# A change to a kernel

A Trainium2 kernel in raw Bass. Each change is traced through the code before it is run; then its result is given, and at the end why.

## The inputs

From the reference program:

~~~python
D_MODEL = 1024
BATCH = 1
SEQ = 1024
DEPTH = 1
N_META = 16
EPS = 1e-6
MLA_HEADS = 8
Q_LORA_RANK = 384
KV_LORA_RANK = 256
QK_NOPE_DIM = 128
QK_ROPE_DIM = 64
V_HEAD_DIM = 128
MLA_WIDTH = MLA_HEADS * V_HEAD_DIM
ROPE_THETA = 10000.0
Q_BLOCK = 128
HGRN_KEY_DIM = 128
HGRN_HEADS = D_MODEL // HGRN_KEY_DIM
HGRN_VAL_DIM = D_MODEL // HGRN_HEADS
HGRN_K_WIDTH = HGRN_HEADS * HGRN_KEY_DIM
HGRN_V_WIDTH = HGRN_HEADS * HGRN_VAL_DIM
CHUNK = 64
SUB_CHUNK = 16
N_SUB = CHUNK // SUB_CHUNK
HGRN_PAD = CHUNK - N_META
D_FF = -(-8 * D_MODEL // (3 * 256)) * 256
IN_SIZES = [Q_LORA_RANK, KV_LORA_RANK, QK_ROPE_DIM,
            HGRN_K_WIDTH, HGRN_K_WIDTH, HGRN_K_WIDTH, HGRN_V_WIDTH, HGRN_V_WIDTH,
            D_MODEL, D_MODEL]
IN_WIDTH = int(sum(IN_SIZES))
IN_SPLIT = [int(v) for v in np.cumsum(IN_SIZES)[:-1]]
kernel_name = "hybrid_mla_hgrn2_gated_encoder"
_drawn_inputs = setup_inputs
def setup_inputs(seed: int = 0) -> dict:
    key = jax.random.key(seed)
    ks = jax.random.split(key, 20)
    f32 = jnp.float32
    nrm = lambda k, shape, fan_in: jax.random.normal(k, shape, f32) * fan_in ** -0.5
    gain = lambda k, shape: 1.0 + 0.02 * jax.random.normal(k, shape, f32)
    return {
        "x": jax.random.normal(ks[0], (BATCH, SEQ, D_MODEL), f32),
        "meta_tokens": jax.random.normal(ks[1], (N_META, D_MODEL), f32),
        "g_mix_pre": gain(ks[2], (DEPTH, D_MODEL)),
        "w_in": nrm(ks[3], (DEPTH, D_MODEL, IN_WIDTH), D_MODEL),
        "g_cq": gain(ks[4], (DEPTH, Q_LORA_RANK)),
        "g_ckv": gain(ks[5], (DEPTH, KV_LORA_RANK)),
        "w_uq": nrm(ks[6], (DEPTH, Q_LORA_RANK, MLA_HEADS * (QK_NOPE_DIM + QK_ROPE_DIM)), Q_LORA_RANK),
        "w_ukv": nrm(ks[7], (DEPTH, KV_LORA_RANK, MLA_HEADS * (QK_NOPE_DIM + V_HEAD_DIM)), KV_LORA_RANK),
        "lb_logits": 0.1 * jax.random.normal(ks[8], (DEPTH + 1, 2, HGRN_K_WIDTH), f32),
        "g_hgrn": gain(ks[9], (DEPTH, HGRN_VAL_DIM)),
        "w_o": nrm(ks[10], (DEPTH, D_MODEL, D_MODEL), D_MODEL),
        "g_mix_post": gain(ks[11], (DEPTH, D_MODEL)),
        "g_ffn_pre": gain(ks[12], (DEPTH, D_MODEL)),
        "w_gate": nrm(ks[13], (DEPTH, D_MODEL, D_FF), D_MODEL),
        "w_up": nrm(ks[14], (DEPTH, D_MODEL, D_FF), D_MODEL),
        "w_down": nrm(ks[15], (DEPTH, D_FF, D_MODEL), D_FF),
        "g_ffn_post": gain(ks[16], (DEPTH, D_MODEL)),
    }
def setup_inputs(seed=0):
    import zlib
    import numpy as np
    out = dict(_drawn_inputs(seed))
    spreads = {}
    factors = {'meta_tokens': 2.798,
     'g_cq': 8.0,
     'g_ckv': 8.0,
     'lb_logits': 22.475,
     'g_hgrn': 25.128,
     'g_mix_post': 3.428,
     'g_ffn_pre': 3.474,
     'g_ffn_post': 17.473}
    for name, (base, spread) in spreads.items():
        noise = np.random.default_rng([zlib.crc32(name.encode()), seed]).standard_normal(out[name].shape)
        drawn = base * np.exp(spread * noise) if base else spread * noise
        out[name] = __import__('jax').numpy.asarray(drawn.astype(out[name].dtype))
    for name, factor in factors.items():
        out[name] = (out[name] * factor).astype(out[name].dtype)
    return out
~~~

## The kernel

This version passes the check below. Parts that the changes do not touch are left out, as marked.

~~~python
from contextlib import ExitStack
import numpy as np
import concourse.bass as bass
from concourse import mybir
F32 = mybir.dt.float32
F32R = mybir.dt.float32r
U32 = mybir.dt.uint32
ACT = mybir.ActivationFunctionType
ALU = mybir.AluOpType
AX = mybir.AxisListType
P = 128
D = 1024
SEQ = 1024
META = 16
L = SEQ + META
# ... lines 16 to 19 left out
KT = D // P
HEADS = 8
Q_RANK, KV_RANK, ROPE = 384, 256, 64
QT, KVT = Q_RANK // P, KV_RANK // P
SM_SCALE = (P + ROPE) ** -0.5
D_FF = 2816
FT = D_FF // P
CH = 128
# ... lines 28 to 30 left out
HALF = 512
GC = HALF // CH
TT = SEQ // P
CHUNKS2 = [(0, HALF), (HALF, HALF)]
CHUNKS3 = [(0, 384), (384, 384), (768, 272)]
IN_HGRN = ["ff", "fb", "q", "hg", "gh", "ga"]
class At:
    def __init__(self, base, j=None, step=1):
        self.base, self.j, self.step = base, j, step
# ... lines 40 to 42 left out
    def index(self):
        return self.base if self.j is None else self.j * self.step + self.base
class Signal:
    def __init__(self, sem, per):
        self.sem, self.per = sem, per
    def wait(self, eng, at, k, lag=0):
# ... lines 49 to 51 left out
        assert at.j is not None or n > 0
        eng.wait_ge(self.sem, n)
def three(pe, out, wh, wl, xh, xl, start, stop):
    pe.matmul(out, wh, xh, start=start, stop=False)
# ... lines 56 to 64 stand in the diff
        return [x[:].rearrange("p (k m) -> p k m", k=KT) for x in (self.raw, self.hi, self.lo)]
    def of_blocks(self):
        return (*self.blocks(), self.sem_in, self.hi_done, self.lo_done)
    def blocks(self):
        return [[x[:, i * KT * P:(i + 1) * KT * P].rearrange("p (k m) -> p k m", k=KT) for i in range(2)]
                for x in (self.raw, self.hi, self.lo)]
    def halves_of_second(self):
        return [[x[:, KT * P + i * HALF:KT * P + (i + 1) * HALF] for i in range(2)]
                for x in (self.raw, self.hi, self.lo)]
def normalize_and_values(nc, t, hn_hi, hn_lo, weights):
    with ExitStack() as c:
        def sb(name, shape, dt=F32):
            return c.enter_context(nc.sbuf_tensor(name, shape, dt))
        X = sb("X", [P, KT, L])
        square = [t.raw[:, i * L:(i + 1) * L] for i in range(4)]
        square_sum, rs = t.raw[:, 4 * L:5 * L], t.raw[:, 5 * L:6 * L]
# ... lines 81 to 187 left out
                def normed_hi(tile):
                    act.wait_ge(scaled, tile + 1)
                    act.copy(hn_hi[:, :, tokens(tile)], X[:, :, tokens(tile)]).then_inc(hn_hi_done, 1)
# ... lines 191 to 354 left out
FWD, BWD = 0, 1
LATENTS = [("ckv", 0), ("cq", 0), ("cq", 1), ("cq", 2), ("ckv", 1), ("kr", 0)]
class Projections:
    def __init__(self, chunks, banks):
        self.chunks, self.banks = chunks, banks
        self.after = [sum(len(x) for x in chunks[:s + 1]) for s in range(6)]
# ... lines 361 to 392 left out
        def sb(name, shape, dt=F32):
            return c.enter_context(nc.sbuf_tensor(name, shape, dt))
        w_raw, w_hi, w_lo, w_in, w_hi_done, w_lo_done = weights.of_blocks()
        raw = {n: t.raw[:, s * L:s * L + (L if n == "ff" else SEQ)] for s, n in enumerate(IN_HGRN)}
        cum, sub, key = ([sb(f"{n}_f", [P, LP])[:, 0:L], sb(f"{n}_b", [P, SEQ])[:]] for n in ("cum", "sub", "key"))
        q, gate = sb("q", [P, SEQ]), sb("gate", [P, SEQ])
# ... lines 399 to 441 left out
        GROUPS = [(FWD, 0), (BWD, 0), (FWD, 1), (BWD, 1)]
        STATE_AFTER = [1, 5, 8, 12, 15]
        def place(dd, name, g=0):
# ... lines 445 to 452 left out
                def load(p, s):
                    w_hi_done.wait(sp, p, s - 1)
                    w_lo_done.wait(sp, p, s - 1)
                    sp.dma_start(w_raw[s % 2][:], dram_block(t.d["w_hgrn"], p.index() * 6 + s)
                                 ).then_inc(w_in[s % 2].sem, 16)
# ... lines 458 to 541 left out
                def weight_hi(p, s):
                    w_in[s % 2].wait(act, p, 16 * (s // 2 + 1))
                    proj_done.wait(act, p, projections(p).after[s - 2] if s >= 2 else 0)
                    act.copy(w_hi[s % 2][:], w_raw[s % 2][:]).then_inc(w_hi_done.sem, 1)
# ... lines 546 to 837 left out
class Latents:
    def __init__(self, t, weights, memory, semaphores):
        def sb(name, shape, dt=F32):
            return memory.enter_context(t.nc.sbuf_tensor(name, shape, dt))
        def signal(name, per):
            return Signal(semaphores.enter_context(t.nc.semaphore(name)), per)
        self.mixed_first = sb("mixed_first", [P, KT, HALF])
        with ExitStack() as place:
            self.mixed_parts = {x: place.enter_context(t.nc.sbuf_tensor(f"mixed_first_{x}", [P, KT, HALF], F32R))
                                for x in ("hi", "lo")}
        self.parts = {(n, x): sb(f"{n}_{x}", [P, k, w], F32R)
                      for n, k, w in (("cq", QT, SEQ), ("ckv", KVT, LK)) for x in ("hi", "lo")}
        self.kr = sb("kr_pair", [P, LP], F32R)
        self.table = sb("rope_table", [P, LP])[:, 0:L]
        self.values_out = [semaphores.enter_context(t.nc.semaphore(f"mv_out{i}")) for i in range(2)]
        self.weights = (*(x[0] for x in weights.blocks()),
                        signal("aw_in", 16), signal("aw_hi_done", 1), signal("aw_lo_done", 1))
def latents(nc, t, lat):
    with ExitStack() as c:
        def sb(name, shape, dt=F32):
            return c.enter_context(nc.sbuf_tensor(name, shape, dt))
        stage = [sb(f"mv_stage{i}", [P, HALF]) for i in range(2)]
        w_raw = [sb(f"lw_raw{i}", [P, KVT, HALF]) for i in range(2)]
        w_hi = [sb(f"lw_hi{i}", [P, KVT, HALF], F32R) for i in range(2)]
        w_lo = [sb(f"lw_lo{i}", [P, KVT, HALF], F32R) for i in range(2)]
        aw_raw, aw_hi, aw_lo, aw_in, aw_hi_done, aw_lo_done = lat.weights
        TILES = [("ckv", 0), ("ckv", 1), ("cq", 0), ("cq", 1), ("cq", 2)]
        width = {"ckv": L, "cq": SEQ, "kr": L}
        chunks = {"ckv": CHUNKS3, "cq": CHUNKS2}
        raw = {x: t.raw[:, s * L:s * L + width[x[0]]] for s, x in enumerate(LATENTS)}
        square = {x: sb(f"l_square_{x[0]}{x[1]}", [P, width[x[0]]]) for x in TILES}
        rs = {n: sb(f"rs_{n}", [P, width[n]]) for n in ("ckv", "cq")}
        hi, lo = ({n: lat.parts[n, x] for n in ("ckv", "cq")} for x in ("hi", "lo"))
# ... lines 871 to 875 left out
        w_hi_done, w_lo_done = sem("lw_hi_done"), sem("lw_lo_done")
# ... lines 877 to 910 left out
                def weight_hi(b):
                    act.wait_ge(w_in[b], 16)
                    act.copy(w_hi[b][:], w_raw[b][:]).then_inc(w_hi_done, 1)
# ... lines 914 to 1000 left out
def attention_heads(nc, t, weights, lat, used):
    with ExitStack() as c:
        def sb(name, shape, dt=F32):
            return c.enter_context(nc.sbuf_tensor(name, shape, dt))
# ... lines 1005 to 1010 left out
        w_raw, w_hi, w_lo, w_in, w_hi_done, w_lo_done = lat.weights
# ... lines 1012 to 1016 left out
        TILES, QS = TT + 1, HALF // P
# ... lines 1018 to 1030 left out
        s_bank = [c.enter_context(nc.psum_tensor(f"a_scores{i}", [P, 2 * HALF], F32)) for i in range(2)]
        bank = [c.enter_context(nc.psum_tensor(f"a_bank{i}", [P, HALF], F32)) for i in range(4)]
        tail_bank, turn_bank, o_bank = bank[0], bank[1:3], bank[3]
        first, second = s_bank[0][:, 0:HALF], s_bank[0][:, HALF:2 * HALF]
        PIECES = [("k", 2 * QT, KVT, ckv, a, w, out) for (a, w), out in zip(KEYS, (first, second, tail_bank[:]))]
# ... lines 1036 to 1116 left out
                    pool.tensor_tensor(v["lo", par][:], v_raw, v["hi", par][:].bitcast(F32), ALU.subtract
                                       ).then_inc(v_lo_done.sem, 1)
# ... lines 1119 to 1144 left out
                        act.copy(k_nope["hi", par][:, key_at(a, w)], src[:, 0:w]).then_inc(piece_hi.sem, 1)
# ... lines 1146 to 1149 left out
                    act.copy(q_nope["hi", half][:], src).then_inc(piece_hi.sem, 1)
                def fold_high(p, half):
                    fold_done.wait(act, p, half + 1)
                    act.copy(q_rope["hi", half][:], o_bank[:]).then_inc(fold_hi.sem, 1)
# ... lines 1154 to 1157 left out
                    act.copy(v["hi", par][:], v_raw).then_inc(v_hi_done.sem, 1)
# ... lines 1159 to 1217 left out
                        dve.tensor_tensor(k_nope["lo", par][:, key_at(a, w)], src[:, 0:w],
                                          k_nope["hi", par][:, key_at(a, w)].bitcast(F32),
                                          ALU.subtract).then_inc(piece_read.sem, 1)
# ... lines 1221 to 1223 left out
                        dve.tensor_tensor(q_nope["lo", half][:], src, q_nope["hi", half][:].bitcast(F32),
                                          ALU.subtract).then_inc(piece_read.sem, 1)
# ... lines 1226 to 1232 left out
                    dve.tensor_tensor(q_rope["lo", half][0:ROPE, :], o_bank[0:ROPE, :],
                                      q_rope["hi", half][0:ROPE, :].bitcast(F32), ALU.subtract
                                      ).then_inc(fold_lo.sem, 1)
# ... lines 1236 to 1272 left out
                    dve.tensor_tensor(lat.mixed_parts["lo"][:, k, :], lat.mixed_first[:, k, :],
                                      lat.mixed_parts["hi"][:, k, :].bitcast(F32), ALU.subtract).then_inc(first_lo, 1)
# ... lines 1275 to 1425 left out
def output_and_ffn(nc, t, weights, mixed_first, mixed_out):
    with ExitStack() as c:
        def sb(name, shape, dt=F32):
            return c.enter_context(nc.sbuf_tensor(name, shape, dt))
        def shared(*tensors):
            with ExitStack() as place:
                return [place.enter_context(nc.sbuf_tensor(n, shape, dt)) for n, shape, dt in tensors]
        MP_ = KT // 2
# ... lines 1434 to 1441 stand in the diff
        in_first = {x: sb(f"ffn_in0_{x}", [P, KT, HALF], F32R) for x in ("hi", "lo")}
        silu, prod = sb("silu", [P, HALF]), sb("prod", [P, HALF])
        first_squares, squares_out = shared(("h_squares", [P, FT - 2 * KT, HALF], F32), ("o_squares", [P, 2, HALF], F32))
        raw_up, combos = sb("raw_up", [P, 2, KT, P]), sb("combos", [P, 4, MP_, P])
        sb("to_row_again", [P, 192])
        up_space, _, sq_sum, gate_space = shared(
            ("up_blocks", [P, MP_, HALF], F32), ("of_second", [P, 3, HALF], F32), ("square_sum", [P, HALF], F32),
            ("gate_blocks", [P, MP_, HALF], F32))
        in_second = {x: sb(f"ffn_in1_{x}", [P, KT, HALF], F32R) for x in ("hi", "lo")}
        x_res, h_first, h_second, squares, y_sum, h_sum, rs, rs2 = shared(
# ... lines 1452 to 1460 stand in the diff
        mixed_raw = x_res
        h = [h_first, h_second]
        square = [squares_out[:, i, :] for i in range(2)]
        ring = [squares[:, i, :] for i in range(2)]
        h_square = [first_squares[:, m, :] for m in range(FT - 2 * KT)] + ring
        out_sum_bank, h_sum_bank, gate_bank, up_bank = bank[2], bank[3], bank[4], bank[5]
        ffn_in = [in_first, in_second]
        K1, K2 = slice(0, MP_), slice(MP_, KT)
        T1, T2, T3, T4 = range(4)
        t_raw = {T1: n[0][:, K1, :], T2: n[1][:, K2, :], T3: n[1][:, K1, :], T4: n[0][:, K2, :]}
        operand = [{x: in_first[x][:, K1, :] for x in in_first}, {x: t_parts[x][:, T2] for x in t_parts},
                   {x: in_first[x][:, K2, :] for x in in_first}, {x: t_parts[x][:, T1] for x in t_parts},
                   {x: t_parts[x][:, T3] for x in t_parts}, {x: in_second[x][:, K2, :] for x in in_second},
                   {x: t_parts[x][:, T4] for x in t_parts}]
# ... lines 1475 to 1492 stand in the diff
        w_hi_done, w_lo_done, w_used = sem("fw_hi_done"), sem("fw_lo_done"), sem("fw_used")
        OUT_BLOCKS = 2 * KT
        TILES = 2 * DIRECT
        DOWN = OUT_BLOCKS + 2 * TILES
        BLOCKS = DOWN + 6 * KT
# ... lines 1498 to 1508 left out
        combined, set_hi_done, set_lo_done, product = (sem(n) for n in ("combined", "set_hi_done", "set_lo_done",
                                                                        "product"))
        p1_copied, taken = sem("p1_copied"), sem("product_taken")
        pair_sig, pair_silu, pair_prod = (sem(n) for n in ("pair_sig", "pair_silu", "pair_prod"))
        hid_out = [sem(f"hid_out{i}") for i in range(2)]
        h_raw_in = [[sem(f"hid_in{s}_{g}") for g in range(6)] for s in range(2)]
        hid_hi, hid_lo, hid_free = sem("hidden_hi_done"), sem("hidden_lo_done"), sem("hidden_free")
        y_copied, y_squared, y_added = sem("f_copied"), sem("f_squared"), sem("f_added")
        zeroed, summed, rs_done = sem("sum_zeroed"), sem("f_summed"), sem("f_rs_done")
# ... lines 1518 to 1521 left out
        LAST_OF_BLOCK = (KT - 1, 2 * KT - 1, FT - 1)
        GROUPS = [range(4 * g, min(4 * g + 4, FT)) for g in range(6)]
        def add_last(eng, by, m):
            eng.wait_ge(f_scaled, KT + m + 1)
            eng.wait_ge(h2_in[1], 32)
            eng.tensor_tensor(y[1][:, m, :], y[1][:, m, :], h2[1][m], ALU.add).then_inc(last_added[by], 1)
        def pair_blocks(mat):
            first = DIRECT + mat // 2 * 2
# ... lines 1530 to 1535 stand in the diff
                return pair_raw(mat, i == 6)[:, k, :]
            return combos[:, {3: 0, 1: 1, 4: 2, 5: 3}[i]]
        def bank_of(mat, i):
            return bank[(PRODUCTS * mat + i) % 8]
        with nc.Block() as block:
            @block.sync
            def _(sp):
                def load(b):
                    if b > 2:
                        sp.wait_ge(w_hi_done, b - 2)
                        sp.wait_ge(w_lo_done, b - 2)
                    if b < OUT_BLOCKS:
                        src = t.d["w_out"][b % KT]
                    elif b < DOWN:
                        src = t.d["w_ffn"][(b - OUT_BLOCKS) % TILES]
                    else:
                        src = t.d["w_ffn"][2 * FT + (b - DOWN) % (3 * KT)]
                    sp.dma_start(w_raw[b % 2][:], src).then_inc(w_in[b % 2], 16)
# ... lines 1554 to 1560 left out
                def store_prod(e):
                    sp.wait_ge(prod_done, e + 1)
                    sp.dma_start(t.d_hidden[e // DIRECT, :, e % DIRECT, :], prod[:]).then_inc(prod_out, 16)
                def load_pair(mat):
                    if mat >= 2:
                        sp.wait_ge(set_lo_done, PRODUCTS * (mat - 1))
                    for i, blk in enumerate(pair_blocks(mat)):
# ... lines 1568 to 1592 stand in the diff
                        sp.wait_ge(last_added["dve"], sum(k not in BY_POOL for k in range(m + n)))
                        sp.wait_ge(last_added["pool"], sum(k in BY_POOL for k in range(m + n)))
# ... lines 1595 to 1600 left out
                for i in range(2):
                    src = t.d_mixed[i * MP_:(i + 1) * MP_].rearrange("k p n -> p k n")
                    sp.dma_start(mixed_raw[:, i * MP_:(i + 1) * MP_, :], src).then_inc(m_in[i], 16)
# ... lines 1604 to 1625 left out
                sp.wait_ge(w_hi_done, DOWN - 1)
                sp.wait_ge(w_lo_done, DOWN - 1)
                load_pair(1)
                store_prod(TILES - 1)
                for mat in range(MATS):
                    pair = mat // 2
                    if mat % 2 == 0 and pair:
# ... lines 1633 to 1660 stand in the diff
                    if b == DOWN + 3 * KT + 16:
                        store(0, 0, KT)
# ... lines 1663 to 1666 left out
            def _(pool):
# ... lines 1668 to 1682 left out
                def product_lo(mat, i):
                    pool.wait_ge(set_hi_done, PRODUCTS * mat + i + 1)
                    pool.tensor_tensor(set_lo[:, i], product_source(mat, i), set_hi[:, i].bitcast(F32), ALU.subtract
                                       ).then_inc(set_lo_done, 1)
                for e in range(OUT_BLOCKS - 1):
                    add_square(e)
                pool.wait_ge(w_lo_done, OUT_BLOCKS - 1)
                weight_lo(OUT_BLOCKS)
                add_square(OUT_BLOCKS - 1)
                for b in range(OUT_BLOCKS + 1, DOWN):
                    weight_lo(b)
# ... lines 1694 to 1700 stand in the diff
            @block.scalar
            def _(act):
                def weight_hi(b):
                    act.wait_ge(w_in[b % 2], 16 * ((b + 1) // 2))
                    if 2 <= b < OUT_BLOCKS + 2:
# ... lines 1706 to 1711 stand in the diff
                    if s:
                        act.wait_ge(used, KT)
# ... lines 1714 to 1723 left out
                def projected(b):
# ... lines 1725 to 1727 left out
                    if b >= 2:
                        before = b - 2
# ... lines 1730 to 1738 left out
                def normed_hi(s, m):
                    act.wait_ge(n_done, KT * s + m + 1)
                    act.copy(ffn_in[s]["hi"][:, m, :], n[s][:, m, :]).then_inc(n_hi, 1)
                def sigmoid(e):
                    act.wait_ge(w_used, 2 * e + 1)
                    act.wait_ge(prod_done, e)
                    act.activation(silu[:], gate_bank[:], ACT.Sigmoid).then_inc(sig_done, 1)
# ... lines 1746 to 1750 left out
                def product_hi(mat, i):
                    act.wait_ge(raw_in[mat % 2], 32 * (mat // 2 + 1))
                    if i in (1, 3, 4, 5):
                        act.wait_ge(combined, 4 * mat + {3: 1, 1: 2, 4: 3, 5: 4}[i])
                    if mat:
                        act.wait_ge(product, PRODUCTS * (mat - 1) + i + 1)
                    elif i == 0:
                        act.wait_ge(t_lo_done, 4)
                    act.copy(set_hi[:, i], product_source(mat, i)).then_inc(set_hi_done, 1)
                def copy_first(mat):
                    act.wait_ge(product, PRODUCTS * mat + 1)
                    if mat:
                        act.wait_ge(taken, 6 * (mat - 1) + 2)
                    act.copy(p1[:], bank_of(mat, 0)[:]).then_inc(p1_copied, 1)
# ... lines 1765 to 1782 stand in the diff
                    act.copy(y[s][:, m, :], y_bank[m % 2][:]).then_inc(y_copied, 1)
                    if e >= 2:
# ... lines 1785 to 1819 left out
                normed_hi(0, 4)
                projected(KT + 6)
                weight_hi(OUT_BLOCKS)
                for m in range(5, KT):
# ... lines 1824 to 1875 stand in the diff
                        if i == 2 and mat % 2:
# ... lines 1877 to 1904 stand in the diff
            @block.vector
            def _(dve):
                def mixed_lo(k):
                    dve.wait_ge(m_hi, k + 1)
                    dve.tensor_tensor(in_second["lo"][:, k, :], mixed_raw[:, k, :], in_second["hi"][:, k, :].bitcast(F32),
                                      ALU.subtract).then_inc(m_lo, 1)
# ... lines 1911 to 1926 left out
                    dve.tensor_tensor(ffn_in[s]["lo"][:, m, :], n[s][:, m, :], ffn_in[s]["hi"][:, m, :].bitcast(F32),
                                      ALU.subtract).then_inc(n_lo, 1)
# ... lines 1929 to 1952 left out
                    dve.tensor_tensor(t_parts["lo"][:, i], t_raw[i], t_parts["hi"][:, i].bitcast(F32), ALU.subtract
                                      ).then_inc(t_lo_done, 1)
                def combine(mat):
                    (a11, a12), (a21, a22) = [[pair_raw(mat, i)[:, k, :] for k in (K1, K2)] for i in range(2)]
                    dve.wait_ge(raw_in[mat % 2], 32 * (mat // 2 + 1))
                    if mat:
                        dve.wait_ge(set_lo_done, PRODUCTS * (mat - 1) + 6)
                    s1, s2, s3, s4 = (combos[:, i] for i in range(4))
                    dve.tensor_tensor(s1, a21, a22, ALU.add).then_inc(combined, 1)
                    dve.wait_ge(combined, 4 * mat + 1)
                    dve.tensor_tensor(s2, s1, a11, ALU.subtract).then_inc(combined, 1)
# ... lines 1964 to 1982 stand in the diff
                        dve.wait_ge(y_added, e)
                    dve.tensor_tensor(sq_sum[:], sq_sum[:], y_square[e % 2][:], ALU.add).then_inc(y_added, 1)
# ... lines 1985 to 2064 left out
                t_lo(4, T4)
                silu_of(6)
                prod_of(6)
# ... lines 2068 to 2121 stand in the diff
                add_result(KT)
                dve.wait_ge(rs_done, 2)
# ... lines 2124 to 2137 left out
            def _(pe):
# ... lines 2139 to 2195 left out
                def down(s, m):
# ... lines 2197 to 2199 left out
                    elif m == 0:
                        pe.wait_ge(taken, 6 * (MATS - 1))
                    else:
                        pe.wait_ge(p1_copied, MATS)
                    for part in range(3):
                        b = DOWN + 3 * e + part
                        pe.wait_ge(w_lo_done, b)
                        fs = range(part * KT, min((part + 1) * KT, FT))
                        for f in fs:
# ... lines 2209 to 2215 stand in the diff
                        last.then_inc(w_used, 1)
                def add_up(s):
# ... lines 2218 to 2220 left out
                    else:
                        pe.wait_ge(taken, 6 * MATS)
# ... lines 2223 to 2244 left out
    def __init__(self, nc, ctx):
        self.nc, self.sems, self.taken = nc, ctx, []
# ... lines 2247 to 2275 left out
def bass_hybrid_encoder_layer(nc, d, out):
    with ExitStack() as ctx:
# ... lines 2278 to 2283 left out
        t.d_h2 = nc.dram_tensor("h2", (P, KT, SEQ), F32, kind="Internal").ap()
        t.d_hidden = nc.dram_tensor("hidden", (2, P, FT, HALF), F32, kind="Internal").ap()
# ... lines 2286 to 2288 left out
        t.consts = ctx.enter_context(nc.sbuf_tensor("consts", [P, N_CONSTS], F32))
        t.gains = ctx.enter_context(nc.sbuf_tensor("gains", [P, N_GAINS], F32))
        t.lb = ctx.enter_context(nc.sbuf_tensor("lb", [P, 2 * HEADS], F32))
# ... lines 2292 to 2298 stand in the diff
                    nc.sbuf_tensor("values_h", [P, TT + 1, P], F32) as t.values_h:
                hn_hi, hn_lo = hi[:, :, 0:L], lo[:, :, 0:L]
                normalize_and_values(nc, t, hn_hi, hn_lo, weights)
                hgrn_heads(nc, t, hn_hi, hn_lo, weights)
            with ExitStack() as of_attention:
                lat = Latents(t, weights, of_attention, ctx)
                latents(nc, t, lat)
                used, t.sems = list(t.taken), ctx
# ... lines 2307 to 2313 left out
def lay_out(x, meta_tokens, g_mix_pre, w_in, g_cq, g_ckv, w_uq, w_ukv, lb_logits, g_hgrn, w_o, g_mix_post,
# ... lines 2315 to 2319 left out
    at = np.cumsum([0, Q_RANK, KV_RANK, ROPE] + [D] * 7)
# ... lines 2321 to 2348 left out
        np.full((P, 1), EPS, np.float32)], axis=1)
# ... lines 2350 to 2362 left out
~~~

## The check

Each version is built for the chip and then run in the instruction-level simulator with its race detector on. The run must end, and the outputs must be finite and agree with the reference within bounds. A version can fail by a data race, a semaphore race, a deadlock, NaN or inf, wrong values, a read of memory that it has not written, or a refusal by the build. The simulator fills memory that was never written with NaN and refuses most reads of bytes that still belong to an earlier tile.

## Change 1, to the kernel above

~~~diff
--- before.py
+++ after.py
@@ -56,9 +56,12 @@
     pe.matmul(out, wh, xl, start=False, stop=False)
     return pe.matmul(out, wl, xh, start=False, stop=stop)
 class Weights:
-    def __init__(self, t, sb):
-        self.raw, self.hi, self.lo = (sb(f"w_{n}", [P, 2 * KT * P], dt)
-                                      for n, dt in (("raw", F32), ("hi", F32R), ("lo", F32R)))
+    def __init__(self, nc, t, sb):
+        self.raw = sb("w_raw", [P, 2 * KT * P], F32)
+        with ExitStack() as place:
+            self.over_hi, self.over_lo = (place.enter_context(nc.sbuf_tensor(f"over_w_{n}", [P, 2 * KT * P], F32))
+                                          for n in ("hi", "lo"))
+        self.hi, self.lo = (sb(f"w_{n}", [P, 2 * KT * P], F32R) for n in ("hi", "lo"))
         self.sem_in = [Signal(t.sem(f"w_in{i}"), 3 * 16) for i in range(2)]
         self.hi_done, self.lo_done = Signal(t.sem("w_hi_done"), 6), Signal(t.sem("w_lo_done"), 6)
     def of_part(self):
@@ -1434,8 +1437,11 @@
         DIRECT = 4
         PAIRS = (FT - DIRECT) // 2
         MATS = 2 * PAIRS
+        LAST_PAIR = FT - 2
+        AHEAD = 5
         PRODUCTS = 7
         w_raw, w_hi, w_lo = weights.blocks()
+        over_hi, over_lo = (x[:].rearrange("p (j n) -> p j n", j=4) for x in (weights.over_hi, weights.over_lo))
         set_hi, set_lo, p1, u2 = shared(*((f"set_{x}", [P, PRODUCTS, MP_, P], F32R) for x in ("hi", "lo")),
                                         ("p_first", [P, HALF], F32), ("u_second", [P, HALF], F32))
         n = [sb(f"normed{i}", [P, KT, HALF]) for i in range(2)]
@@ -1452,9 +1458,6 @@
             ("x_res", [P, KT, HALF], F32), ("h_first", [P, KT, HALF], F32), ("h_second", [P, KT, HALF], F32),
             ("h_squares_ring", [P, 2, HALF], F32), ("out_sum", [P, HALF], F32), ("h_sum", [P, HALF], F32),
             ("f_rs", [P, HALF], F32), ("f_rs2", [P, HALF], F32))
-        _, late_first, _, late_second = shared(
-            ("of_t_hi", [P, 3 * MP_, HALF], F32), ("late_first", [P, MP_, HALF], F32),
-            ("of_t_lo", [P, 3 * MP_, HALF], F32), ("late_second", [P, MP_, HALF], F32))
         t_parts = {x: sb(f"t_{x}", [P, 4, MP_, HALF], F32R) for x in ("hi", "lo")}
         bank = [c.enter_context(nc.psum_tensor(f"f_bank{i}", [P, HALF], F32)) for i in range(8)]
         mixed = [mixed_first, in_second]
@@ -1475,18 +1478,31 @@
         up_block = [up_space[:, i, :] for i in range(4)]
         gate_block, hid = [gate_space[:, i, :] for i in range(2)], [gate_space[:, 2 + i, :] for i in range(2)]
         v_sum, u3 = silu, prod
-        def hidden(x, f):
-            place = [(in_first, K1), (T2, None), (in_first, K2), (T1, None), (T3, None), (in_second, K2)][f // 4]
-            if place[1] is None:
-                return t_parts[x][:, place[0], f % 4, :]
-            return place[0][x][:, place[1].start + f % 4, :]
+        def hidden(x, s, f):
+            if s == 0:
+                p = f + 4 if f < LAST_PAIR - 1 else f - LAST_PAIR + 1
+            elif f < AHEAD:
+                p = 24 + f if f < 4 else 3
+            else:
+                return hidden(x, 0, f - AHEAD)
+            place, first = [(in_first, 0), (t_parts, T2), (in_first, MP_), (t_parts, T1), (t_parts, T3),
+                            (in_second, MP_), (t_parts, T4)][p // 4]
+            if place is t_parts:
+                return t_parts[x][:, first, p % 4, :]
+            return place[x][:, first + p % 4, :]
+        def hidden_raw(s, f):
+            if s == 0:
+                if f >= LAST_PAIR:
+                    return hid[f - LAST_PAIR]
+                return (four(0), over_hi, over_lo, four(1), four(0))[f // 4][:, f % 4, :]
+            return four((1, 0, 2, 3, 1, 0)[f // 4])[:, f % 4, :]
         def four(i):
             return (raw_up[:].rearrange("p a k m -> p (a k m)").rearrange("p (j n) -> p j n", j=4),
                     combos[:].rearrange("p a k m -> p (a k m)").rearrange("p (j n) -> p j n", j=4),
-                    up_space[:], gate_space[:], late_first[:], late_second[:])[i]
+                    up_space[:], gate_space[:])[i]
         y = [n[0], n[1]]
         y_square = [silu, prod]
-        h2 = [[four(2 + 2 * s + m // 4)[:, m % 4, :] for m in range(KT)] for s in range(2)]
+        h2 = [[four(((2, 3), (0, 1))[s][m // 4])[:, m % 4, :] for m in range(KT)] for s in range(2)]
         y_bank, sum_bank, rs_bank = bank[6:8], bank[0], bank[1]
         sem = t.sem
         w_in = [sem(f"fw_in{i}") for i in range(2)]
@@ -1530,6 +1546,8 @@
             return [2 * (first + i) + (mat % 2 == 0) for i in range(2)]
         def pair_raw(mat, i):
             return w_raw[i] if mat % 2 else raw_up[:, i]
+        def at_pair(pair, i):
+            return 4 * pair + ((0, 1, 3, 2)[i] if pair == PAIRS - 1 else i)
         def product_source(mat, i):
             if i in (0, 2, 6):
                 k = K1 if i == 0 else K2
@@ -1568,25 +1586,28 @@
                         sp.dma_start(pair_raw(mat, i)[:], t.d["w_ffn"][blk]).then_inc(raw_in[mat % 2], 16)
                 def store_pair(pair, i):
                     f, half = ((0, 0), (1, 1), (0, 1), (1, 0))[i]
-                    sp.wait_ge(pair_prod, 4 * pair + i + 1)
+                    sp.wait_ge(pair_prod, at_pair(pair, i) + 1)
                     sp.dma_start(t.d_hidden[half, :, DIRECT + 2 * pair + f, :], hid[i % 2]).then_inc(hid_out[i % 2], 16)
                 def load_hidden(s, g):
-                    if s == 0 and g == 0:
-                        sp.wait_ge(set_lo_done, PRODUCTS * (MATS - 1))
-                    elif s == 0 and g == 1:
-                        sp.wait_ge(set_lo_done, PRODUCTS * MATS)
-                    elif s == 0:
-                        sp.wait_ge(hid_lo, 4 * (g - 1))
-                    elif g < 2:
-                        sp.wait_ge(hid_lo, 4 * (g + 5) if g == 0 else FT)
-                    place = g % 2 if s == 0 else g
+                    if s == 0:
+                        if g in (1, 2):
+                            sp.wait_ge(w_used, 2 * TILES)
+                        elif g == 4:
+                            sp.wait_ge(hid_lo, 4)
+                        else:
+                            sp.wait_ge(set_lo_done, PRODUCTS * (MATS - (g == 0)))
+                    elif g == 2:
+                        sp.wait_ge(pair_prod, 4 * PAIRS)
+                    else:
+                        sp.wait_ge(hid_lo, {0: 16, 1: LAST_PAIR, 3: FT, 4: FT + 4, 5: FT + 6}[g])
                     fs = GROUPS[g]
-                    sp.dma_start(four(place)[:, 0:len(fs), :], t.d_hidden[s, :, fs.start:fs.stop, :]
+                    place = (four(0), over_hi, over_lo, four(1), four(0))[g] if s == 0 else four((1, 0, 2, 3, 1, 0)[g])
+                    sp.dma_start(place[:, 0:len(fs), :], t.d_hidden[s, :, fs.start:fs.stop, :]
                                  ).then_inc(h_raw_in[s][g], 16)
                 def load_h2(s):
                     sp.wait_ge(hid_lo, FT + (16 if s == 0 else FT))
                     for i in range(2):
-                        sp.dma_start(four(2 + 2 * s + i), t.d_h2[:, 4 * i:4 * i + 4, s * HALF:(s + 1) * HALF]
+                        sp.dma_start(four(((2, 3), (0, 1))[s][i]), t.d_h2[:, 4 * i:4 * i + 4, s * HALF:(s + 1) * HALF]
                                      ).then_inc(h2_in[s], 16)
                 def store(s, m, n):
                     if s:
@@ -1633,28 +1654,28 @@
                         store_pair(pair - 1, 3)
                     if mat + 2 < MATS:
                         load_pair(mat + 2)
-                    elif mat == MATS - 1:
-                        load_hidden(0, 0)
-                        load_hidden(0, 1)
-                        load(DOWN)
-                        load(DOWN + 1)
-                    if mat % 2:
+                    if mat == MATS - 2:
+                        for g in (1, 2, 0):
+                            load_hidden(0, g)
+                    if mat % 2 and mat != MATS - 1:
                         for i in range(3):
                             store_pair(pair, i)
-                            if mat == MATS - 1:
-                                for g in ((2, 3), (4,), ())[i]:
-                                    load_hidden(0, g)
-                store_pair(PAIRS - 1, 3)
+                load_hidden(0, 3)
+                load(DOWN)
+                load(DOWN + 1)
                 for i in range(2):
-                    sp.wait_ge(hid_out[i], 16 * 2 * PAIRS)
-                load_hidden(0, 5)
-                for b in range(DOWN + 2, BLOCKS):
+                    sp.wait_ge(hid_out[i], 16 * 2 * (PAIRS - 1))
+                load_hidden(0, 4)
+                load(DOWN + 2)
+                store_pair(PAIRS - 1, 1)
+                load(DOWN + 3)
+                store_pair(PAIRS - 1, 2)
+                for i in range(2):
+                    sp.wait_ge(hid_out[i], 16 * (2 * PAIRS - 1))
+                for b in range(DOWN + 4, BLOCKS):
                     load(b)
-                    if b == DOWN + 6:
-                        for g in range(2, 6):
-                            load_hidden(1, g)
-                        for g in range(2):
-                            load_hidden(1, g)
+                    if b - DOWN in (6, 8, 10, 12, 17, 24):
+                        load_hidden(1, (6, 8, 10, 12, 17, 24).index(b - DOWN))
                     if b == DOWN + 3 * KT + 4:
                         load_h2(0)
                         load_h2(1)
@@ -1694,7 +1715,8 @@
                 for mat in range(MATS):
                     for i in range(PRODUCTS):
                         product_lo(mat, i)
-                for b in range(DOWN, BLOCKS):
+                pool.wait_ge(w_lo_done, DOWN + 1)
+                for b in range(DOWN + 2, BLOCKS):
                     weight_lo(b)
                 for m in BY_POOL:
                     add_last(pool, "pool", m)
@@ -1706,6 +1728,8 @@
                         act.wait_ge(o_done, b - 1)
                     elif b >= OUT_BLOCKS + 2:
                         act.wait_ge(w_used, b - 1 - OUT_BLOCKS)
+                    if b == DOWN:
+                        act.wait_ge(hid_lo, 8)
                     act.copy(w_hi[b % 2][:], w_raw[b % 2][:]).then_inc(w_hi_done, 1)
                 def inverse_rms_of(dst, src, summed_, used, done, s):
                     act.wait_ge(summed_, s + 1)
@@ -1765,18 +1789,26 @@
                 def pair_sigmoid(mat, i):
                     pair = mat // 2
                     act.wait_ge(taken, 6 * mat + (2, 4, 5, 6)[i])
-                    if pair or i >= 2:
+                    if pair == PAIRS - 1 and i == 2:
+                        act.wait_ge(hid_lo, LAST_PAIR + 1)
+                    elif pair or i >= 2:
                         act.wait_ge(hid_out[i % 2], 16 * (2 * pair + i // 2))
                     act.activation(hid[i % 2], gate_block[i % 2], ACT.Sigmoid).then_inc(pair_sig, 1)
                 def hidden_hi(s, f):
-                    act.wait_ge(h_raw_in[s][f // 4], 16)
-                    if s and f in LAST_OF_BLOCK:
-                        act.wait_ge(w_used, 2 * TILES + 3 * (KT - 1) + f // KT + 1)
-                    elif s:
-                        act.wait_ge(hid_free, f + 1 - f // KT)
+                    if s == 0 and f >= LAST_PAIR:
+                        act.wait_ge(pair_prod, at_pair(PAIRS - 1, 3 * (f - LAST_PAIR)) + 1)
                     else:
-                        act.wait_ge(product, PRODUCTS * (MATS - 1) + f // 4 + 1)
-                    act.copy(hidden("hi", f), four(f // 4 % 2 if s == 0 else f // 4)[:, f % 4, :]).then_inc(hid_hi, 1)
+                        act.wait_ge(h_raw_in[s][f // 4], 16)
+                    before = f - AHEAD
+                    if s == 0:
+                        act.wait_ge(product, PRODUCTS * (MATS - 1) + (f // 4 + 2 if f < LAST_PAIR else 1))
+                    elif before < 0:
+                        act.wait_ge(product, PRODUCTS * MATS)
+                    elif before in LAST_OF_BLOCK:
+                        act.wait_ge(w_used, 2 * TILES + 3 * (KT - 1) + before // KT + 1)
+                    else:
+                        act.wait_ge(hid_free, before + 1 - before // KT)
+                    act.copy(hidden("hi", s, f), hidden_raw(s, f)).then_inc(hid_hi, 1)
                 def result(s, m):
                     e = s * KT + m
                     act.wait_ge(w_used, 2 * TILES + 3 * e + 3)
@@ -1824,52 +1856,51 @@
                     normed_hi(0, m)
                 projected(KT + 7)
                 weight_hi(OUT_BLOCKS + 1)
+                weight_hi(OUT_BLOCKS + 2)
                 sigmoid(0)
-                weight_hi(OUT_BLOCKS + 2)
                 o_inverse_rms(1)
+                weight_hi(OUT_BLOCKS + 3)
                 for m in range(2):
                     square_h_second(m)
-                weight_hi(OUT_BLOCKS + 3)
+                weight_hi(OUT_BLOCKS + 4)
+                sigmoid(1)
                 for m in range(2, 4):
                     square_h_second(m)
-                sigmoid(1)
-                weight_hi(OUT_BLOCKS + 4)
+                weight_hi(OUT_BLOCKS + 5)
                 for m in range(4, 6):
                     square_h_second(m)
-                weight_hi(OUT_BLOCKS + 5)
+                weight_hi(OUT_BLOCKS + 6)
+                sigmoid(2)
                 for m in range(6, 8):
                     square_h_second(m)
-                sigmoid(2)
-                weight_hi(OUT_BLOCKS + 6)
                 weight_hi(OUT_BLOCKS + 7)
                 h_inverse_rms(1)
-                for m in range(4):
-                    normed_hi(1, m)
+                weight_hi(OUT_BLOCKS + 8)
                 sigmoid(3)
-                weight_hi(OUT_BLOCKS + 8)
-                for m in range(4, KT):
+                for m in range(3):
                     normed_hi(1, m)
                 weight_hi(OUT_BLOCKS + 9)
+                for m in range(3, KT):
+                    normed_hi(1, m)
+                weight_hi(OUT_BLOCKS + 10)
                 sigmoid(4)
-                weight_hi(OUT_BLOCKS + 10)
                 t_hi(1, T1)
                 weight_hi(OUT_BLOCKS + 11)
                 t_hi(2, T3)
+                weight_hi(OUT_BLOCKS + 12)
+                sigmoid(5)
                 t_hi(3, T2)
-                sigmoid(5)
-                weight_hi(OUT_BLOCKS + 12)
+                weight_hi(OUT_BLOCKS + 13)
                 t_hi(4, T4)
-                weight_hi(OUT_BLOCKS + 13)
+                weight_hi(OUT_BLOCKS + 14)
                 sigmoid(6)
-                weight_hi(OUT_BLOCKS + 14)
                 weight_hi(OUT_BLOCKS + 15)
                 for i in range(PRODUCTS - 2):
                     product_hi(0, i)
                 sigmoid(7)
                 for i in range(PRODUCTS - 2, PRODUCTS):
                     product_hi(0, i)
-                for mat in range(MATS):
-                    last = mat == MATS - 1
+                for mat in range(MATS - 1):
                     for i in range(PRODUCTS):
                         if i == 0:
                             copy_first(mat)
@@ -1877,28 +1908,41 @@
                             pair_sigmoid(mat, 0)
                         if i > 3 and mat % 2:
                             pair_sigmoid(mat, i - 3)
-                        if not last:
-                            product_hi(mat + 1, i)
-                        elif i < 5:
-                            if i == 3:
-                                weight_hi(DOWN)
-                                weight_hi(DOWN + 1)
-                            for f in GROUPS[i]:
-                                hidden_hi(0, f)
-                for f in GROUPS[5]:
+                        product_hi(mat + 1, i)
+                copy_first(MATS - 1)
+                for g in range(2):
+                    for f in GROUPS[g]:
+                        hidden_hi(0, f)
+                pair_sigmoid(MATS - 1, 0)
+                for f in GROUPS[2]:
                     hidden_hi(0, f)
+                weight_hi(DOWN)
+                weight_hi(DOWN + 1)
+                for f in GROUPS[3]:
+                    hidden_hi(0, f)
+                pair_sigmoid(MATS - 1, 1)
+                for f in GROUPS[4]:
+                    hidden_hi(0, f)
+                hidden_hi(0, LAST_PAIR)
+                pair_sigmoid(MATS - 1, 3)
+                weight_hi(DOWN + 2)
+                hidden_hi(0, LAST_PAIR + 1)
+                pair_sigmoid(MATS - 1, 2)
                 act.preload_act_table_set("natural_log_exp_and_others")
                 for e in range(2 * KT):
                     if e:
                         result((e - 1) // KT, (e - 1) % KT)
+                    if e in (4, 5):
+                        for f in range(3 * (e - 4), min(3 * (e - 3), AHEAD)):
+                            hidden_hi(1, f)
                     for part in range(3):
                         if e == KT - 1:
-                            for f in range(part * KT, min((part + 1) * KT, FT)):
+                            for f in (range(AHEAD, 12), range(12, 20), range(20, FT))[part]:
                                 hidden_hi(1, f)
                         if e == KT + 1 and part == 1:
                             inverse_rms(0)
                         b = DOWN + 3 * e + part + 2
-                        if b < BLOCKS:
+                        if DOWN + 2 < b < BLOCKS:
                             weight_hi(b)
                 result(1, KT - 1)
                 inverse_rms(1)
@@ -1964,19 +2008,23 @@
                     dve.tensor_tensor(s3, a11, a21, ALU.subtract).then_inc(combined, 1)
                     dve.wait_ge(combined, 4 * mat + 2)
                     dve.tensor_tensor(s4, a12, s2, ALU.subtract).then_inc(combined, 1)
-                def after_product(mat, i):
-                    dve.wait_ge(product, PRODUCTS * mat + i + 1)
                 def pair_silu_of(mat, i):
-                    pair = mat // 2
-                    dve.wait_ge(pair_sig, 4 * pair + i + 1)
+                    at = at_pair(mat // 2, i) + 1
+                    dve.wait_ge(pair_sig, at)
                     dve.tensor_tensor(hid[i % 2], hid[i % 2], gate_block[i % 2], ALU.mult).then_inc(pair_silu, 1)
-                    dve.wait_ge(pair_silu, 4 * pair + i + 1)
+                    dve.wait_ge(pair_silu, at)
                     dve.tensor_tensor(hid[i % 2], hid[i % 2], up_block[(0, 3, 1, 2)[i]], ALU.mult
                                       ).then_inc(pair_prod, 1)
                 def hidden_lo(s, f):
                     dve.wait_ge(hid_hi, FT * s + f + 1)
-                    dve.tensor_tensor(hidden("lo", f), four(f // 4 % 2 if s == 0 else f // 4)[:, f % 4, :],
-                                      hidden("hi", f).bitcast(F32), ALU.subtract).then_inc(hid_lo, 1)
+                    dve.tensor_tensor(hidden("lo", s, f), hidden_raw(s, f), hidden("hi", s, f).bitcast(F32), ALU.subtract
+                                      ).then_inc(hid_lo, 1)
+                def weight_lo_down(b):
+                    dve.wait_ge(w_hi_done, b)
+                    if b == DOWN:
+                        dve.wait_ge(hid_lo, 12)
+                    dve.tensor_tensor(w_lo[b % 2][:], w_raw[b % 2][:], w_hi[b % 2][:].bitcast(F32),
+                                      ALU.subtract).then_inc(w_lo_done, 1)
                 def add_result(e):
                     dve.wait_ge(y_squared, e + 1)
                     if e % KT:
@@ -2068,54 +2116,65 @@
                 combine(0)
                 silu_of(7)
                 prod_of(7)
-                for mat in range(MATS):
-                    gate, last = mat % 2, mat == MATS - 1
+                def take(mat, i, out, made, made_at):
+                    dve.wait_ge(product, PRODUCTS * mat + i + 1)
+                    if made_at:
+                        dve.wait_ge(taken, 6 * mat + made_at)
+                    return dve.tensor_tensor(out, made[:], bank_of(mat, i)[:], ALU.add)
+                for mat in range(MATS - 1):
+                    gate = mat % 2
                     into = [gate_block[i % 2] for i in range(4)] if gate else [up_block[i] for i in (0, 3, 1, 2)]
-                    def take(i, out, made, made_at):
-                        after_product(mat, i)
-                        if made_at:
-                            dve.wait_ge(taken, 6 * mat + made_at)
-                        return dve.tensor_tensor(out, made[:], bank_of(mat, i)[:], ALU.add)
                     if mat and not gate:
                         pair_silu_of(mat - 1, 3)
-                    if not last:
-                        combine(mat + 1)
+                    combine(mat + 1)
                     dve.wait_ge(p1_copied, mat + 1)
-                    take(1, u2[:], p1, 0).then_inc(taken, 1)
-                    if last:
-                        for f in GROUPS[0]:
-                            hidden_lo(0, f)
-                    take(2, into[0], p1, 0).then_inc(taken, 1)
-                    take(3, v_sum[:], u2, 1).then_inc(taken, 1)
+                    take(mat, 1, u2[:], p1, 0).then_inc(taken, 1)
+                    take(mat, 2, into[0], p1, 0).then_inc(taken, 1)
+                    take(mat, 3, v_sum[:], u2, 1).then_inc(taken, 1)
                     if gate:
                         pair_silu_of(mat, 0)
-                    if last:
-                        for f in GROUPS[1]:
-                            hidden_lo(0, f)
                     if mat == 0:
                         dve.wait_ge(prod_out, 16 * TILES)
-                    take(4, u3[:], u2, 1)
-                    take(4, into[1], v_sum, 3).then_inc(taken, 1)
+                    take(mat, 4, u3[:], u2, 1)
+                    take(mat, 4, into[1], v_sum, 3).then_inc(taken, 1)
                     if gate:
                         pair_silu_of(mat, 1)
-                    if last:
-                        for f in GROUPS[2]:
-                            hidden_lo(0, f)
-                    take(5, into[2], v_sum, 3).then_inc(taken, 1)
+                    take(mat, 5, into[2], v_sum, 3).then_inc(taken, 1)
                     if gate:
                         pair_silu_of(mat, 2)
-                    if last:
-                        for f in GROUPS[3]:
-                            hidden_lo(0, f)
-                    take(6, into[3], u3, 4).then_inc(taken, 1)
-                pair_silu_of(MATS - 1, 3)
-                for g in (4, 5):
+                    take(mat, 6, into[3], u3, 4).then_inc(taken, 1)
+                def group_lo(g):
                     for f in GROUPS[g]:
                         hidden_lo(0, f)
+                end = MATS - 1
+                dve.wait_ge(p1_copied, MATS)
+                take(end, 1, u2[:], p1, 0).then_inc(taken, 1)
+                group_lo(0)
+                take(end, 2, gate_block[0], p1, 0).then_inc(taken, 1)
+                group_lo(1)
+                take(end, 3, v_sum[:], u2, 1).then_inc(taken, 1)
+                pair_silu_of(end, 0)
+                group_lo(2)
+                weight_lo_down(DOWN)
+                take(end, 4, u3[:], u2, 1)
+                take(end, 4, gate_block[1], v_sum, 3).then_inc(taken, 1)
+                weight_lo_down(DOWN + 1)
+                pair_silu_of(end, 1)
+                group_lo(3)
+                take(end, 5, gate_block[0], v_sum, 3).then_inc(taken, 1)
+                take(end, 6, gate_block[1], u3, 4).then_inc(taken, 1)
+                group_lo(4)
+                hidden_lo(0, LAST_PAIR)
+                pair_silu_of(end, 3)
+                hidden_lo(0, LAST_PAIR + 1)
+                pair_silu_of(end, 2)
                 clear_sum(0)
                 for m in range(KT - 1):
                     add_result(m)
-                for f in range(FT):
+                    if m in (3, 4):
+                        for f in range(3 * (m - 3), min(3 * (m - 2), AHEAD)):
+                            hidden_lo(1, f)
+                for f in range(AHEAD, FT):
                     hidden_lo(1, f)
                 add_result(KT - 1)
                 clear_sum(1)
@@ -2209,7 +2268,7 @@
                             if m == 0:
                                 pe.wait_ge(hid_lo, FT * s + f + 1)
                             last = three(pe, y_bank[m % 2][:], w_hi[b % 2][:, f - fs.start, :],
-                                         w_lo[b % 2][:, f - fs.start, :], hidden("hi", f), hidden("lo", f), f == 0,
+                                         w_lo[b % 2][:, f - fs.start, :], hidden("hi", s, f), hidden("lo", s, f), f == 0,
                                          f == FT - 1)
                             if e == KT - 1 and f not in LAST_OF_BLOCK:
                                 last.then_inc(hid_free, 1)
@@ -2292,7 +2351,7 @@
         t.omlb = ctx.enter_context(nc.sbuf_tensor("one_minus_lb", [P, 2 * HEADS], F32))
         t.momlb = ctx.enter_context(nc.sbuf_tensor("minus_one_minus_lb", [P, 2 * HEADS], F32))
         ctx.enter_context(nc.sbuf_tensor("to_row", [P, 40], F32))
-        weights = Weights(t, lambda name, shape, dt: ctx.enter_context(nc.sbuf_tensor(name, shape, dt)))
+        weights = Weights(nc, t, lambda name, shape, dt: ctx.enter_context(nc.sbuf_tensor(name, shape, dt)))
         with nc.sbuf_tensor("raw", [P, RAW], F32) as raw:
             t.raw = raw
             with nc.sbuf_tensor("hn_hi", [P, KT, LP], F32R) as hi, nc.sbuf_tensor("hn_lo", [P, KT, LP], F32R) as lo, \
~~~

### Trace

1. Hunks in order.
- `Weights` adds `over_hi`/`over_lo`, F32 aliases of `w_hi`/`w_lo`.
- `LAST_PAIR=20` and `AHEAD=5` are added, and the `late_*` aliases go.
- `hidden(x,s,f)`, `hidden_raw`, `four` and `h2` move slots; `at_pair` reorders the last pair.
- SP: `load_hidden`, `load_h2` and the tail of stores and loads change.
- Pool skips the lo parts of blocks 32 and 33.
- ACT: `weight_hi(DOWN)` gets a wait, `pair_sigmoid` and `hidden_hi` change, and the direct phase and the tail are reordered.
- DVE: `weight_lo_down`, the unrolled last mat, and early `hidden_lo(1,·)`.
- PE: `hidden` takes `s`.

2. Aliases. `over_w_hi` and `over_w_lo` are allocated after `w_raw`, then released. `w_hi` and `w_lo` follow in the same order with the same 8 KiB size, so `over_hi` lies on `w_hi` and `over_lo` on `w_lo`. Viewed with j=4, each holds 4×512 elements. No space is added.

3. Constants: FT=22, PAIRS=9, MATS=18, TILES=8, DOWN=32, BLOCKS=80. A doubt: does `w_hi_done` count block b as b or b+1? `act.wait_ge(w_in[b % 2], 16 * ((b + 1) // 2))` and PE's `wait_ge(w_lo_done, b)` say b. So `load(b)` waiting for b-2 is right.

4. Slots of `hidden(·,0,f)`: f=0..18 take p=4..22, and f=19,20,21 take p=0,1,2. Group p//4 is the operand of product p//4. For f=0, p is 4, product 1, and the wait is 119+2. For f=16..18, product 5, the wait is 125. f=19 also waits 125, and f=20,21 need only product 0 and wait 120. For s=1, f=0..3 take T4 and f=4 takes p=3, after 126. No slot is written before its product completes.

5. s=1, f≥5 reuses slot f-5. For f=5 the wait is `hid_free`≥1. For f=12, before=7, it is `w_used`≥16+21+1=38. For f=13, before=8, it is 9-1=8, and f 0..8 without 7 are eight increments. For f=21, before=16, it is 15, matching 17 less two. All close on PE's reads in down(0,7).

6. Loads over the weights: `load_hidden(0,1)` and `(0,2)` wait `w_used`≥16, so PE has finished block 31. SP earlier waited `w_hi_done` and `w_lo_done` for 31, so ACT and Pool have finished too. The pair phase uses `set_hi`/`set_lo`. Return to weights: `weight_hi(32)` waits `hid_lo`≥8, which covers f4..7 of `over_hi`. `weight_lo_down(32)` waits `hid_lo`≥12, covering f8..11 of `over_lo`. Block 33 follows on the same engines after those waits.

7. Could these loads read DRAM before the stores land? At mat 16, SP first waits `pair_prod`≥32 in `store_pair(7,3)`. That follows `pair_sigmoid(15,2)` and `(15,3)`, each waiting `hid_out`≥240, so pairs 0..6 have landed; g=1,2 need pairs 0..3. g=0 needs the direct stores, which DVE awaited with `prod_out`. g=3 needs pairs 4,5. g=4 needs 6,7 and follows `hid_out`≥256 on both. The last half-1 stores are awaited at 16·17=272, since each buffer has 16+1 stores. These are completion counts, not queue order, which the Trainium skill's DMA page says does not order a load behind an earlier store.

8. Destinations. g=0 goes to `raw_up` after `set_lo_done`≥119, so mat 16 is consumed. g=3 goes to `combos` after 126, which also frees `w_raw` for `load(32)`. g=4 reuses `raw_up` after `hid_lo`≥4. For s=1: g=0 `combos` after 16; g=1 `raw_up` after 20; g=2 `up_space` after `pair_prod`≥36; g=3 `gate_space` after `hid_lo`≥22, with 36 and 272 passed earlier. g=4 waits 26. g=5 waits only 28 while f4..7 lie in `raw_up`; but it writes `[:, 0:2]`, over f4,5 alone, and 28 covers them. h2 waits 38 and 44, as needed.

9. Last pair runs i=0,1,3,2. `hid[0]` gets i=0 (half 0, f=20), read at `pair_prod`≥33. `hid[1]` gets i=1, stored at 34. i=3 (half 0, f=21) waits `hid_out[1]`≥272 and is read at 35. i=2 waits `hid_lo`≥21 and is stored at 36. `at_pair` + 1 gives 33,34,36,35 for i=0..3, agreeing with ACT's and DVE's order.

10. Deadlock at the tail? ACT `pair_sigmoid(17,0)` needs `taken` 104, which DVE gives after `group_lo(0)`; ACT did that hi part before. `weight_hi(32)` needs `hid_lo` 8, given by `group_lo(1)`. DVE then runs silu 0, `group_lo(2)`, `weight_lo_down(32)`, takes 4 (106), block 33, and silu 1, whose sigmoid needs `taken` 106. ACT runs `weight_hi(33)`, group 3, then that sigmoid. SP issues `load_hidden(0,4)`, `load(34)` (needs 32), and `store_pair(8,1)` (needs 34), so ACT's 272 arrives. `weight_hi(34)` needs `w_used` 17: PE's block 32 with f0..7, nothing later. Its bank 6 needs `taken`≥102. `store_pair(8,2)` needs ACT's final sigmoid, which needs no later load. No cycle.

11. `w_lo_done` has two incrementing engines. DVE's 32 follows `w_hi_done` 32, hence SP's wait for 31; Pool waits 33 before block 34. Ordered. The guard `DOWN + 2 < b` avoids a second `weight_hi(34)`.

12. AHEAD: ACT at e=4 makes f0..2 after `result(0,3)`; DVE after `add_result(3)`. e=5 makes f3,4. SP's `hid_lo`≥26 sits after `load(49)`, while e=5 needs only block 46 used. At e=7, f5..11 need block 53, f12..19 block 54, and f20,21 block 55; each weight is issued before its use. SP's g=5 comes after `load(56)`, needing 54 and `hid_lo` 28. This runs through.

13. Direct phase: does an earlier `weight_hi` stop ACT? `weight_hi(18+2e)` needs gate tile e, and `sigmoid(e-1)` always stands before it. `weight_hi(26)` needs block 24 on half 1, after all `normed_hi(1,·)`. Weight 20 now precedes squares 2,3 and weight 22 precedes squares 6,7. Whether PE or DVE places square sums before those tiles is in left-out lines, so this stays open.

14. DVE's last mat: `gate_block[0]` is rewritten by take 5 after silu 0, and `gate_block[1]` by take 6 after silu 1; both `pair_silu` waits passed. `u3` and `v_sum` become `y_square` only after `taken` 108. Products of mat 17 use banks 7,0..5, so y bank 6 is free and bank 7 follows `p1_copied`≥18.

15. No printed line shows a fault. The riskiest new access is the DMA of hidden tiles over `w_hi`/`w_lo`, closed by `sp.wait_ge(w_used, 2 * TILES)` on entry and the `hid_lo` 8 and 12 waits on return. The residual risk is the ACT reordering against unseen PE and DVE order. The forecast is a pass.

Verdict before the run: it passes the check (chance of passing: 82 in 100).

### Result

The version passed the check. It also gave the right result on a Trainium2 chip.

## Why change 1 passed

A near version failed with a data race:

~~~text
RaceCondition: Single-core race (core 0)
WRITE(square_sum) without proper synchronization with prior op READ(ffn_in1_hi) which is PE instruction #9607, but this WRITE is only synchronized with PE instructions through #9571.
Prior Instruction I-14539 :  PE Matmult out=[dt.float32@f_bank6_set:[[512, 128], [1, 512]]] in=[dt.float32r@ffn_in1_hi_set+3584:[[4096, 128], [1, 512]], dt.float32r@w_lo_set+384:[[2048, 128], [1, 128]]] start_tensor_calc=False stop_tensor_calc=False tile_size=(128, 128) tile_position=(0, 0) 
Current Instruction I-11693 : DVE Memset out=[dt.float32@square_sum_set:[[512, 128], [1, 512]]] mode=Const constant=0  update:S[sum_zeroed]++1
~~~

From that version to this one (the hunks that bear on the fault; 4 others are left out):

~~~diff
--- before.py
+++ after.py
@@ -1439,5 +1439,5 @@
         MATS = 2 * PAIRS
         LAST_PAIR = FT - 2
-        AHEAD = 6
+        AHEAD = 5
         PRODUCTS = 7
         w_raw, w_hi, w_lo = weights.blocks()
@@ -1481,9 +1481,7 @@
         def hidden(x, s, f):
             if s == 0:
-                p = f + 4 if f < LAST_PAIR else f - LAST_PAIR
-            elif f < 4:
-                p = 24 + f
+                p = f + 4 if f < LAST_PAIR - 1 else f - LAST_PAIR + 1
             elif f < AHEAD:
-                p = f - 2
+                p = 24 + f if f < 4 else 3
             else:
                 return hidden(x, 0, f - AHEAD)
~~~

The risky place is slot 7 of `ffn_in1_hi`. By the allocation order, `up_blocks` (4 tiles), `of_second` (3) and `square_sum` (1) alias the bytes that `in_second` takes next. `square_sum` is therefore the tile at 7·512 = 3584, or p = 23 in `hidden`. `clear_sum(0)` and `add_result` use it while half 0's down products run.

The near version had `p = f + 4 if f < LAST_PAIR`, which put hidden tile 19 of half 0 at p = 23. The message shows this pair: a PE read at `ffn_in1_hi_set+3584` with weights at `w_lo_set+384` (index 3, f = 16+3 = 19), against `DVE Memset` of `square_sum`. It is likely the memset of `clear_sum(0)`. Nothing orders it behind the PE read, and it would also zero a live operand. The rule comes from the code's aliases and the message: one live use per byte range.

The passing version has `p = f + 4 if f < LAST_PAIR - 1 else f - LAST_PAIR + 1`. Half 0 then takes p = 4..22 and 0..2, half 1 adds 24..27 and 3, and p = 23 is never used. Losing that tile forces `AHEAD = 5`. Slot reuse in half 1 is held by `hid_free` and `w_used`.

The trace in hindsight. The forecast was right. Step 4's slot map (p = 4..22, then 0..2) holds the deciding fact, but the trace never asked what else lies on p = 23, so `square_sum` went unexamined. Step 15 named another access as riskiest. Step 12, "f12..19 block 54" and "f20,21 block 55", is false for two tiles. f = 12 has before = 7 and waits `w_used` 38, the end of block 53. f = 20 has before = 15 and waits 39, the end of block 54. Only f = 21 needs a read inside block 55. Neither slip changes the order. Step 13 rested its doubt on left-out PE and DVE lines; the result settles it for this build.

To carry over. When a change moves tiles among slots of a tensor that aliases others, list for every slot each other name on those bytes and when it is written. A running sum on one slot forbids an operand there while the sum is live.
